# A change to a kernel

A Trainium2 kernel in raw Bass. Each change is traced through the code before it is run; then its result is given, and at the end why.

## The inputs

From the reference program:

~~~python
D_MODEL = 2048
BATCH = 1
SEQ = 256
DEPTH = 1
MIX_WIDTH = D_MODEL
POOL_WIDTH = MIX_WIDTH // 2
RWKV_WIDTH = MIX_WIDTH - POOL_WIDTH
POOL_WINDOWS = (2, 4, 8, 16)
N_POOL_GROUPS = len(POOL_WINDOWS)
POOL_GROUP = POOL_WIDTH // N_POOL_GROUPS
HEAD_SIZE = 64
N_RWKV_HEADS = RWKV_WIDTH // HEAD_SIZE
D_DECAY_LORA = 64
D_AAA_LORA = 64
D_MV_LORA = 32
D_GATE_LORA = 160
D_FF = 4 * D_MODEL
D_PLE = 256
NORM_EPS = 1e-6
GN_EPS = 64e-5
SHIFT_WIDTH = 3 * RWKV_WIDTH + D_DECAY_LORA + D_AAA_LORA + D_GATE_LORA
IN_WIDTH = POOL_WIDTH + SHIFT_WIDTH
GLA_HEADS = 4
GLA_DK = D_MODEL // 16
GLA_DV = D_MODEL // 8
GLA_GATE_RANK = 16
GLA_GATE_TAU = 16.0
GLA_CHUNK = 64
CONV_WIDTH = 4
NSA_HEADS = 8
NSA_KV_HEADS = 2
NSA_GROUP = NSA_HEADS // NSA_KV_HEADS
NSA_HEAD_DIM = 128
CMP_BLOCK = 32
CMP_STRIDE = 16
CMP_HIDDEN = 128
SEL_BLOCK = 64
SEL_TOPK = 16
WINDOW = 512
Q_BLOCK = 128
D_FF_2 = -(-8 * D_MODEL // (3 * 256)) * 256
EPS = 1e-6
NEG = -1e30
GLA_QK = GLA_HEADS * GLA_DK
def setup_inputs(seed=0):
    out = dict(first_inputs(seed))
    for name, value in second_inputs(seed + 1).items():
        if name != "x":
            out[name + "_2"] = value
    return out
def setup_inputs(seed=0):
    import zlib
    import numpy as np
    out = dict(_drawn_inputs(seed))
    spreads = {}
    factors = {'attn_norm': 3.089,
     'k_k': 6.054,
     'gn_g': 6.863,
     'gn_b': 6.575,
     'mlp_norm': 2.685,
     'ple_norm': 174.383,
     'attn_norm_g_2': 4.241,
     'gla_gate_w2_2': 3.24,
     'gla_gate_b_2': 64.0,
     'gla_norm_g_2': 6.719,
     'nsa_q_norm_g_2': 8.0,
     'nsa_kc_norm_g_2': 200.0,
     'nsa_ks_norm_g_2': 26.646,
     'nsa_kw_norm_g_2': 23.585,
     'cmp_k_pos_2': 8.0,
     'cmp_v_pos_2': 22.983,
     'ffn_norm_g_2': 12.669}
    for name, (base, spread) in spreads.items():
        noise = np.random.default_rng([zlib.crc32(name.encode()), seed]).standard_normal(out[name].shape)
        drawn = base * np.exp(spread * noise) if base else spread * noise
        out[name] = __import__('jax').numpy.asarray(drawn.astype(out[name].dtype))
    for name, factor in factors.items():
        out[name] = (out[name] * factor).astype(out[name].dtype)
    return out
~~~

## The kernel

This version passes the check below. Parts that the changes do not touch are left out, as marked.

~~~python
from contextlib import ExitStack
import numpy as np
import concourse.bass as bass
from concourse import mybir
F32 = mybir.dt.float32
ALU = mybir.AluOpType
ACT = mybir.ActivationFunctionType
AX = mybir.AxisListType.X
P = 128
T = 256
TT = T // P
D = 2048
KT = D // P
# ... lines 14 to 59 left out
    parts, at = constants(), 0
# ... lines 61 to 76 left out
SIGNALS = """
    w_used const_loaded zeroed rows_loaded norm_turned waup_loaded gup_loaded y_ready x_loaded sum_step
    out_stored w_low x_low rms_placed side_turned z_copied x1_low in_low head_sums wa_ready kk_squared head_acts
# ... lines 80 to 87 left out
    w_high x0_loaded x1_loaded n1_dve n1_act x1_high in_high wag_shifted lc_ready sd_ready gn_var gn_root
# ... lines 89 to 93 left out
def build(nc, inp, consts, out):
    ctx = ExitStack()
    places = {}
    def sbuf(name, shape, *r32_places):
        t = ctx.enter_context(nc.sbuf_tensor(name, shape, F32))
        at = nc.sbuf_base - 4 * int(np.prod(shape[1:]))
        places[name] = [(c, n, nc.alloc_sbuf_tensor_at(f"{name}_r{c}", [P, n], mybir.dt.float32r, offset=at + 4 * c))
                        for c, n in r32_places]
        return t
    def r32(ap, early=False):
        end = ap.offset + sum((n - 1) * step for step, n in list(ap.ap)[1:])
        known = places[ap.tensor.name]
        if ap.tensor.name == "arena":
            known = known[-EARLY:] if early else known[:-EARLY]
        for c, n, t in known:
            if c <= ap.offset and end < c + n:
                return bass.AP(tensor=t, offset=ap.offset - c, ap=[[n, P]] + [list(d) for d in ap.ap][1:])
    def high_of(ap, early=False):
        return r32(ap, early).bitcast(F32)
    xs = sbuf("xs", [P, TT, D])
    actT = sbuf("actT", [P, KT, T], (0, KT * T))
    ring = sbuf("ring", [P, 2, KT * CW], *((2048 * j, 2048) for j in range(8)))
# ... lines 116 to 125 stand in the diff
    R32_AT += [(SWL_AT, 56 * KT)]
    R32_AT += [(at // 8 * 8, n + 8) for at, n in ((Z_AT, 2048), (GA_AT, 2048))]
    EARLY = 2
    arena = sbuf("arena", [P, NA], *R32_AT)
    PS = ctx.enter_context(nc.psum_tensor("PS", [P, 8, 512], F32))
    S = {n: ctx.enter_context(nc.semaphore(n)) for n in SIGNALS.split()}
    def con(name):
        at, n = CONST_AT[name]
        return cst[:, at:at + n]
    def col(name, i=0):
        return pcol[:, COL[name] + i:COL[name] + i + 1]
    def split(v, dims):
        if len(dims) == 2:
            return v.rearrange("p (a b) -> p a b", a=dims[0])
        if len(dims) == 3:
            return v.rearrange("p (a b c) -> p a b c", a=dims[0], b=dims[1])
        if len(dims) == 4:
            return v.rearrange("p (a b c d) -> p a b c d", a=dims[0], b=dims[1], c=dims[2])
        return v
    def area(at, *dims):
        n = int(np.prod(dims))
        assert at + n <= NA, (at, dims)
        return split(arena[:, at:at + n], dims)
# ... lines 149 to 160 left out
    def unit_at(s, j):
        return ring[:, s, 2048 * j:2048 * (j + 1)]
    def half_at(s, q):
        return ring[:, s, 1024 * q:1024 * (q + 1)]
    def slot(s):
        return ring[:, s, :].rearrange("p (k n) -> p k n", k=KT)
    LO, HI = slice(0, C), slice(C, P)
    HALF = [LO, HI]
    ss, ms, sq, rs = (small[:, 2 * i:2 * i + 2] for i in range(4))
    gnm, gnv, gns = (small[:, 8 + 16 * i:24 + 16 * i] for i in range(3))
# ... lines 171 to 182 left out
    wag = area(AR_AT, KT, 288)
# ... lines 184 to 191 left out
    XH1, XL1 = ([unit_at(0, 2 * i + h).rearrange("p (k t) -> p k t", k=8) for h in range(2)] for i in range(2))
# ... lines 193 to 200 left out
    omu = small[:, 8:32]
# ... lines 202 to 208 left out
    bonus = zr
    Ytok = area(16 * ZW, TT, RW)
    waup = xflat[:, 0:RW]
    PW = T + 16
    ZP = xflat[:, RW:RW + HM * PW].rearrange("p (m t) -> p m t", m=HM)
    PB = [xflat[:, RW + HM * PW + i * PW:RW + HM * PW + (i + 1) * PW] for i in range(2)]
    SD = [area(SD_AT, HM, C), ring[:, 1, 0:HM * C].rearrange("p (m i) -> p m i", m=HM)]
    DIF = VM
    GT = area(B + 2048, HM, T)
    XN1 = area(B, TT, D)
    gain1 = small[:, 64:80]
    RB1 = area(AR_AT + 5632, T)
    chunk_sums = small[:, 56:64].rearrange("p (t c) -> p t c", t=TT)
    gain4 = small[:, 64:80]
    scaled_sums = small[:, 80:88].rearrange("p (t c) -> p t c", t=TT)
    rs_fin, rs_n4, rs_sq, rs_gate, rs_n5, scaled_ss = (small[:, 88 + 2 * i:90 + 2 * i] for i in range(6))
    SQ_AT = 26000
    square_out = area(SQ_AT, CW)
    diagonal = area(SQ_AT, TT, P)
    RB = con("levels")[:, 0:T]
    frow = area(25088, P)[0:16]
# ... lines 230 to 236 stand in the diff
    RQ = [area(8240 + 1024 * b, 4, T) for b in range(2)]
    pproj = area(8240, 4, 2, CW)
    ptok = area(AR_AT + 8192, TT, 256)
    pT = area(AR_AT + 8192, 2, T)
    fing = area(8240, 4, CW)
    TOK = {"n2": (HTH, HTL), "n3": (HTH, HTL), "n4": (XH, actT), "n5": (XH, HTL)}
    GC = 16 * (T + 3)
    ZG = area(0, 16, T + 3)
    LB = area(0, GH, T)
    WD = [area(1024 + 1024 * i, GH, T) for i in range(2)]
    Q1 = area(3072, GH, T)
    VTOK = area(0, TT, RW)
    KTOK = area(2048, TT, GH, GDK)
    GOQ = area(HTL_AT, 16, T)
    CV = area(GC + 4096, 16, T)
    OT = area(GC + 4096, TT, RW)
    XC = [area(10288 + 992 * i, CB, 31) for i in range(2)]
    actf = actT[:, :, :].rearrange("p k t -> p (k t)")
    gate_sb = split(actf[:, 3072:4096], (TT, CW))
    LRG, gates = area(16432, T), area(16688, TT, 24)
    LR = LRG[0:16]
    MX, SM, WT = (area(16736 + 48 * i, TT, 3, NH) for i in range(3))
    QSQ, KSQ = area(HTL_AT, 8, T), area(GC + 4096, 4, T)
# ... lines 260 to 263 left out
    SWH, SW = area(24064, KT, SWM), area(SWL_AT, KT, SWM)
# ... lines 265 to 269 left out
    GDEC = small[:, 8:8 + GH * NCH].rearrange("p (h c) -> p h c", h=GH)
# ... lines 271 to 280 left out
    PSW = [area(HIW_AT, 2, NH, P), area(XH_AT, 2, NH, T)]
# ... lines 282 to 285 left out
    HIO = [area(at, 1024) for at in (18944, 19968, HTL_AT, HTL_AT + 1024)]
# ... lines 287 to 291 left out
    def wcols(name, c0, n=CW, k0=0, nk=KT):
        return W[name].rearrange("(k p) n -> p k n", p=P)[:, k0:k0 + nk, c0:c0 + n]
    N_WAG, N_KRV, N_POOL, N_SMALL, N_OUT, N_F1, N_GATE = 0, 1, 7, 9, 10, 14, 46
    N_GLA, N_KCVC, N_KSVS, N_KWVW, N_GOQ, N_CMP, N_OUT2, N_REST2, N_F2, N_END = 50, 54, 55, 56, 57, 61, 62, 64, 66, 104
    F1_PARTS = 4
    F2_PARTS, F2_GROUPS = 3, 3
    F2_LAST = FF2 // CW - F2_PARTS * F2_GROUPS
    F2_N = 2 * F2_GROUPS + 4
    UNITS = {4: (0, 1, 2, 3), 3: (0, 1, 2), 2: (0, 2)}
    def used(n, i=None, per=2, unit=4):
        v = 4 * n + unit
        return v if i is None else i * (4 * per) + v
    def split_count(n, j, i=None, per=2):
# ... lines 305 to 307 left out
        return v if i is None else i * (4 * per) + v
# ... lines 309 to 311 left out
    def counts(units, j):
        q = units.index(j)
        return (units[q + 1] if q + 1 < len(units) else 4) - j
# ... lines 315 to 322 left out
    def _(sp):
        def load(n, dsts, srcs, i=None, per=2):
            for h in range(2):
                if n >= 2:
                    whole = n - 2 in (N_POOL, N_POOL + 1, N_SMALL)
                    sp.wait_ge(S["w_used"], used(n - 2, i, per, 4 if whole else 2 * (h + 1)))
                sp.dma_start(dsts[h], srcs[h]).then_inc(S[f"w_loaded{2 * (n % 2) + h}"], 16)
        def k_halves(n, name, c0, nc=CW, k0=0, nk=KT // 2, i=None, per=2, step=0, k_step=0):
# ... lines 331 to 340 left out
            load(n, dsts, srcs, i, per)
        def column_halves(n, name, c0, i=None, per=2, step=0):
            w = W[name].rearrange("(k p) n -> p k n", p=P)
            dsts, srcs = [], []
            for h in range(2):
                at = c0 + h * CW // 2
                dsts.append(ring[:, n % 2, 4096 * h:4096 * (h + 1)].rearrange("p (k n) -> p k n", k=KT))
                srcs.append(w[:, :, slice(at, at + CW // 2) if i is None else slice(i * step + at, i * step + at + CW // 2)])
            load(n, dsts, srcs, i, per)
# ... lines 350 to 360 left out
        for t, rows in enumerate(ROWS):
            at = 0
            for name, n in rows:
# ... lines 364 to 366 left out
                elif name == "mu_tail":
                    dst, src = prow[at:at + 1, t, 0:32], W["mu_shift"][26 * P:].unsqueeze(0)
                elif name == "r_k":
                    src = W["r_k"].rearrange("(r e) c -> r (e c)", e=2)
                elif name == "gla_conv_w_2":
# ... lines 372 to 376 left out
        def unit_load(n, j):
            if n > N_KRV:
                sp.wait_ge(S["w_used"], used(n - 1, unit=j + 1))
# ... lines 380 to 385 left out
            sp.dma_start(unit_at(1, j).rearrange("p (k n) -> p k n", k=8 if n < N_POOL else KT), src)\
# ... lines 387 to 389 left out
        sp.wait_ge(S["norm_turned"], KT // 2)
# ... lines 391 to 396 left out
        sp.wait_ge(S["w_used"], used(N_POOL + 1, unit=2))
        sp.dma_start(gup, W["g_up"][0:P]).then_inc(S["gup_loaded"], 16)
        sp.dma_start(gup2, W["g_up"][P:]).then_inc(S["gup_loaded"], 16)
        sp.wait_ge(S["w_used"], used(N_POOL + 1, unit=3))
# ... lines 401 to 403 left out
        sp.wait_ge(S["w_used"], used(N_SMALL))
        sp.dma_start(xs[:], xin).then_inc(S["x_loaded"], 16)
        for n in range(N_OUT + 1, N_F1):
            k_halves(n, "w_out", CW * (n - N_OUT))
        for i in range(F1_PARTS):
            for c in range(4):
                column_halves(N_F1 + c, "w_ffn_up", CW * c, i, 8, 4 * CW)
            for g in range(4):
                k_halves(N_F1 + 4 + g, "w_ffn_down", CW * g, i=i, per=8, k_step=KT)
        load_loop(N_GATE, 4, "w_ple_gate", 0)
        for i in range(2):
            for j in range(2):
                column_halves(N_GLA + j, "w_in_2", j * CW, i, step=2 * CW)
# ... lines 417 to 422 left out
        for n in range(N_OUT2, N_F2):
# ... lines 424 to 426 left out
        def ffn2_part(n, c0, groups, i=None):
            for m in range(groups):
                for j, name in enumerate(("w_gate_2", "w_up_2")):
                    column_halves(n + 2 * m + j, name, c0 + m * CW, i, F2_N, F2_GROUPS * CW)
            for g in range(4):
                k_halves(n + 2 * groups + g, "w_down_2", CW * g, k0=c0 // P, nk=(8, 4) if groups == 3 else 4,
                         i=i, per=F2_N, k_step=4 * F2_GROUPS)
        for i in range(F2_PARTS):
            ffn2_part(N_F2, 0, F2_GROUPS, i)
        ffn2_part(N_F2 + F2_PARTS * F2_N, F2_PARTS * F2_GROUPS * CW, F2_LAST)
# ... lines 437 to 441 left out
    def _(pe):
        def loaded(n, i=None):
            v = 16 * (n // 2 + 4)
            for h in range(2):
                pe.wait_ge(S[f"w_loaded{2 * (n % 2) + h}"], v if i is None else i * 16 + v)
        def rows_out(n, dst, m, k_tiles=KT, f0=0):
            for k in range(k_tiles):
                mm = pe.matmul(dst, slot(n % 2)[:, k, f0:f0 + m], actT[:, k, :], start=(k == 0), stop=(k == k_tiles - 1))
            return mm
        def chunk_rows(n, g, tiles=4):
            for f in range(tiles):
                mm = rows_out(n, half(g)[:, f, :], P, f0=f * P)
            return mm
        def three(dst, weights, tokens, first, last, early=False):
            (wh, wl), (xh, xl) = weights, tokens
            for q, (w, x) in enumerate(((wh, xh), (wh, xl), (wl, xh))):
                mm = pe.matmul(dst, r32(w, early), r32(x, early), start=first and q == 0, stop=last and q == 2)
            return mm
        def split_rows(n, g, tokens, i=None, per=2, fresh=None):
            xh, xl = tokens
            for j in range(4):
                pe.wait_ge(S["w_low"], split_count(n, j, i, per))
# ... lines 464 to 470 stand in the diff
                            pe.wait_ge(S["x_low"], XSPLIT[fresh] + 5 + k // 2)
                        c = slice(f * P, (f + 1) * P)
                        mm = three(pair[g][:, f, h * T:(h + 1) * T], (wh[:, k, c], wl[:, k, c]),
                                   (xh[:, k0 + k, :], xl[:, k0 + k, :]), k0 + k == 0, k0 + k == KT - 1)
                    if f:
                        mm.then_inc(S["w_used"], 1)
                    if fresh and j == 0 and f == (fresh == "n4"):
                        turn(fresh, 3)
        def turn(p, c):
            pe.wait_ge(S["sum_step"], CLOSES[p] + c + 1)
            banks = 2 if p == "n4" else 4
            for j in (2 * c, 2 * c + 1):
                if j >= banks:
                    pe.wait_ge(S["x_low"], XSPLIT[p] + j - banks + 1)
                for q in range(2):
                    for t in range(TT):
                        k = 2 * j + q
                        mm = pe.transpose(PS[:, 8 - banks + j % banks, q * T + t * P:q * T + (t + 1) * P],
                                          xs[:, t, k * P:(k + 1) * P], ident)
                mm.then_inc(S["norm_turned"], 1)
        def split_tokens(n, out, xh, xl, i=None, per=2, units=UNITS[4], ready=None, after=None):
            for q, j in enumerate(units):
# ... lines 493 to 499 stand in the diff
                        mm = three(out[:, t, :], (xh(x)[:, tok], xl(x)[:, tok]), (wh[:, k, :], wl[:, k, :]),
                                   x == 0, x == 4 * len(units) - 1)
                mm.then_inc(S["w_used"], counts(units, j))
                if after and q in after:
                    after[q]()
        def first_tokens():
            pe.wait_ge(S["const_loaded"], 32)
            pe.transpose(PS[:, 7, 0:16], arow, ident[0:16, 0:16]).then_inc(S["side_turned"], 1)
            for j in range(KT // 2):
                pe.wait_ge(S["x0_loaded" if j < 4 else "x1_loaded"], 16)
                if j == 7:
                    pe.wait_ge(S["n1_dve"], 1)
                for q in range(2):
                    for t in range(TT):
                        k = 2 * j + q
                        mm = pe.transpose(PS[:, j, q * T + t * P:q * T + (t + 1) * P], xs[:, t, k * P:(k + 1) * P], ident)
                mm.then_inc(S["norm_turned"], 1)
        def factors_over_rows(n):
            pe.wait_ge(S["rms_placed"], TT * (n + 1))
            for t in range(TT):
                mm = pe.matmul(PS[:, 4, t * P:(t + 1) * P], con("ones"), diagonal[:, t, :], start=True, stop=True)
# ... lines 521 to 523 left out
        def narrow(f, n):
            for k in range(KT):
# ... lines 526 to 530 left out
                mm = pe.matmul(half(0)[0:n, f, :], wag[:, k, f * P:f * P + n], actT[:, k, :], start=(k == 0), stop=(k == KT - 1))
# ... lines 532 to 540 left out
        def split_kr(n):
            pe.wait_ge(S["z_copied"], n)
            for j in range(4):
# ... lines 544 to 548 left out
                wh, wl = (a.rearrange("p (k n) -> p k n", k=8) for a in (high_at(u), unit_at(1, j)))
                for f in range(2):
                    for k in range(8):
                        c = slice(f * P, (f + 1) * P)
                        mm = three(pair[n % 2][:, f, h * T:(h + 1) * T], (wh[:, k, c], wl[:, k, c]),
                                   (XH1[j % 2][:, k, :], XL1[j % 2][:, k, :]), k0 + k == 0, k0 + k == KT - 1, True)
# ... lines 555 to 598 left out
        def pool_tile(q, half):
            u = 24 + q
            if half == 0:
# ... lines 602 to 604 left out
                elif q != 5:
                    pe.wait_ge(S["z_copied"], 7 + q if q < 5 else 8 + q)
            wh, wl = (a.rearrange("p (k n) -> p k n", k=KT) for a in (high_at(u), unit_at(1, q % 4)))
            for k in range(8 * half, 8 * half + 8):
                mm = three(PS[:, pool_bank(q), 0:T], (wh[:, k, :], wl[:, k, :]),
                           (XH1[half][:, k - 8 * half, :], XL1[half][:, k - 8 * half, :]), k == 0, k == KT - 1, True)
# ... lines 611 to 748 left out
        for i in range(F1_PARTS):
            if i == F1_PARTS - 1:
# ... lines 751 to 755 left out
            for c in range(4):
# ... lines 757 to 760 left out
                split_rows(N_F1 + c, c % 2, TOK["n2"], i, 8, fresh="n2" if i == c == 0 else None)
            for g in range(4):
# ... lines 763 to 766 left out
                if i == F1_PARTS - 1 and g == 1:
                    pe.wait_ge(S["side_copied"], 1)
                    pe.wait_ge(S["rs_ready"], 1)
                split_tokens(N_F1 + 4 + g, pair[g % 2], lambda k: XH[:, k, :], lambda k: actT[:, k, :], i, 8,
                             ready=(lambda q: pe.wait_ge(S["ffn1_low"], i * 4 + (q + 1))) if g == 0 else None,
                             after={0: lambda: turn("n3", g - 1)} if i == F1_PARTS - 1 and g else None)
# ... lines 773 to 782 left out
        for c in range(4):
            pe.wait_ge(S["sum_step"], SUM["gate"] + c - 1)
            split_tokens(N_GATE + c, pair[c % 2], lambda k: gh[:, k, :], lambda k: gl[:, k, :],
# ... lines 786 to 788 left out
        for c in range(4):
# ... lines 790 to 792 left out
            split_rows(N_GLA + c, c % 2, TOK["n4"], fresh="n4" if c == 0 else None)
            if c == 0:
                factors_over_rows(1)
        def half_unit(n, q):
            g, j, e = n % 2, q // 2, q % 2
            pe.wait_ge(S["w_low"], half_count(n, q))
            h, k0 = j // 2, j % 2 * 8 + 4 * e
            wh, wl = (a.rearrange("p (k n) -> p k n", k=4) for a in (HIH[q % 4], half_at(n % 2, q)))
            for f in range(2):
                c = slice(f * P, (f + 1) * P)
                for k in range(4):
                    dst, x = pair[g][:, f, h * T:(h + 1) * T], (XH[:, k0 + k, :], actT[:, k0 + k, :])
                    first, last = k0 + k == 0, k0 + k == KT - 1
                    if n in (N_KSVS, N_KWVW) and h == 1:
                        mm = three(dst, (x[0][:, c], x[1][:, c]), (wh[:, k, :], wl[:, k, :]), first, last)
                    else:
                        mm = three(dst, (wh[:, k, c], wl[:, k, c]), x, first, last)
            mm.then_inc(S["w_used" if e else "half_used"], 1)
        for n in range(N_KCVC, N_GOQ):
# ... lines 812 to 814 left out
            if n == N_KSVS:
                pe.wait_ge(S["w_low"], NARROW)
                for k in range(KT):
                    mm = three(PS[0:SWM, 4, 0:T], (SWH[:, k, :], SW[:, k, :]), (XH[:, k, :], actT[:, k, :]),
                               k == 0, k == KT - 1)
# ... lines 820 to 844 left out
        def gate_query(c, *units, between=None):
            n = N_GOQ + c
            for j in units:
# ... lines 848 to 964 left out
        def first_half(*qs):
            for q in qs:
# ... lines 967 to 969 left out
                pe.wait_ge(S["w_low"], half_count(n, q % 8))
# ... lines 971 to 974 left out
                wh, wl = (a.rearrange("p (k n) -> p k n", k=2) for a in (HIO[q % 4], half_at(n % 2, q % 8)))
                for k in range(2):
                    for t in range(TT):
                        x, tok = 2 * (q % 4) + k, slice(t * P, (t + 1) * P)
                        mm = three(first_sums[c][:, t, :], (XH2[:, x, tok], actT[:, x, tok]), (wh[:, k, :], wl[:, k, :]),
# ... lines 980 to 1020 left out
            for q, (s, kt) in enumerate(parts):
                g = g0 + q
                pe.wait_ge(S["pt_copied"], g + 1)
                if s == 2:
                    mm = pe.matmul(o, VCMP[:, kv, :], PTC[g % 4], start=False, stop=True)
                else:
                    mm = pe.matmul(o, VSW[:, s, kt, kv * DH:(kv + 1) * DH], PTR[g % 4], start=(q == 0), stop=False)
                mm.then_inc(S["pt_used"], 1)
                if q + 4 < len(parts):
                    turned(q + 4)
        pe.wait_ge(S["cs_read"], 2)
        pe.wait_ge(S["sum_step"], SUM["first2"] + 2)
        attention(0, 0, 8)
        attention(0, 1, 9)
        first_half(10, 11)
        attention(1, 0, 12)
        attention(1, 1, 13)
        first_half(14, 15)
        pe.wait_ge(S["att_out"], TT * KVH)
        for c in range(4):
            n = N_REST2 + c // 2
            if c >= 2:
# ... lines 1043 to 1049 stand in the diff
                        mm = three(pair[c % 2][:, t, :], (XH2[:, x, tok], actT[:, x, tok]), (wh[:, k, :], wl[:, k, :]),
                                   x == 8, x == KT - 1)
                mm.then_inc(S["w_used"], 1)
                if j % 2 == 0 and c:
                    turn("n5", c - 1)
        def ffn2_part(n, groups, silus, sums, i=None, per=F2_N):
            def at(v, step):
                return v if i is None else i * step + v
            units = UNITS[groups]
            for m in range(groups):
                if m == 0:
                    pe.wait_ge(S["sum_step"], at(sums - 1, 4))
                else:
                    pe.wait_ge(S["ffn2_scaled"], at(silus + m, F2_GROUPS))
                split_rows(n + 2 * m, 0, TOK["n5"], i, per, fresh="n5" if i == m == 0 else None)
                if i == m == 0:
                    factors_over_rows(2)
                if m == 0:
                    pe.wait_ge(S["sum_step"], at(sums, 4))
                else:
                    pe.wait_ge(S["ffn2_mul"], at(silus + m, F2_GROUPS))
                split_rows(n + 2 * m + 1, 1, TOK["n5"], i, per)
            for g in range(4):
# ... lines 1073 to 1076 left out
                split_tokens(n + 2 * groups + g, pair[g % 2], lambda k: HTH[:, k, :], lambda k: actT[:, k, :], i, per, units,
                             (lambda q: pe.wait_ge(S["ffn2_low"], at(silus + q + 1, F2_GROUPS))) if g == 0 else None)
        for i in range(F2_PARTS):
            ffn2_part(N_F2, F2_GROUPS, 0, SUM["ffn2"], i)
        ffn2_part(N_F2 + F2_PARTS * F2_N, F2_LAST, F2_PARTS * F2_GROUPS, SUM["ffn2"] + 4 * F2_PARTS)
    @block.scalar
    def _(act):
# ... lines 1084 to 1088 left out
        def copy(dst, src, scale=1.0):
            return act.activation(dst, src, ACT.Copy, scale=scale)
# ... lines 1091 to 1099 left out
        def scaled_squares(c):
            act.wait_ge(S["chunk_scaled"], c + 1)
            for t in range(TT):
                act.wait_ge(S["chunk_summed"], SUMMED["scaled"] - 8 + 2 * c + t)
                act.activation(square_out, xs[:, t, CW * c:CW * (c + 1)], ACT.Square,
                               accum_out=scaled_sums[:, t, c:c + 1]).then_inc(S["chunk_summed"], 1)
        def tokens_high(p, gain, c):
            banks = 2 if p == "n4" else 4
            for j in (2 * c, 2 * c + 1):
                act.wait_ge(S["norm_turned"], KT // 2 * NORMS[p] + j + 1)
                for q in range(2):
                    k = 2 * j + q
                    by = gain4[:, k:k + 1] if p == "n4" else col(gain, k)
                    ins = copy(r32(TOK[p][0][:, k, :]), PS[:, 8 - banks + j % banks, q * T:(q + 1) * T], by)
                ins.then_inc(S["x_high"], 1)
        def norm_chunk(p, gain, c):
            squares(p, c)
            tokens_high(p, gain, c)
        def high(n, js, i=None, per=2, units=UNITS[4], free=False):
            for j in js:
                if j % 2 == 0:
# ... lines 1121 to 1128 stand in the diff
        for j in range(1, KT // 2, 2):
            act.wait_ge(S["norm_turned"], j + 1)
            for q in range(2):
                k = 2 * j + q
                ins = copy(actT[:, k, :], PS[:, j, q * T:(q + 1) * T], gain1[:, k:k + 1])
            ins.then_inc(S["n1_act"], 1)
        act.activation(XN1[:, 0, :], xs[:, 0, :], ACT.Square, accum_out=ss[:, 0:1]).then_inc(S["chunk_summed"], 1)
        root("n1")
        for h in range(2):
            act.wait_ge(S["n1_dve"], 6 + h)
            copy(r32(XH1[h]), XN1[:, h, :].rearrange("p (k t) -> p k t", k=8)).then_inc(S["x1_high"], 1)
        def high1(n, *js):
            for j in js:
                u = 4 * (n - N_KRV) + j
                act.wait_ge(S[f"w_loaded{j}"], 16 * n)
                if high_free(u):
                    act.wait_ge(S["w_used"], high_free(u))
                copy(r32(high_at(u), True), unit_at(1, j)).then_inc(S["in_high"], 1)
        high1(1, 0, 1)
        act.wait_ge(S["side_turned"], 2)
        copy(pcol[:], PS[:, 5, 0:2 * P]).then_inc(S["z_copied"], 1)
# ... lines 1150 to 1157 left out
        def z_out(n):
            act.wait_ge(S["w_used"], used(n))
            at = (8, 12, 0, 4, 16, 20)[n - N_KRV]
            for i in range(4):
                z, mu = pair[n % 2][:, i % 2, i // 2 * T:(i // 2 + 1) * T], col("mu_shift", at + i)
                copy(Z[:, at + i, 1:ZW], z, omu[:, at + i:at + i + 1])
                ins = copy((VM if at < 16 else tmp1)[:, (at + i) % 8, :], z, mu)
# ... lines 1165 to 1176 left out
        for m in range(HM):
            copy(kk[:, m, :], zk[:, m, :], col("k_k", m))
# ... lines 1179 to 1202 left out
        copy(kk.rearrange("p m t -> p (m t)"), banks4).then_inc(S["head_acts"], 1)
        high1(6, 3)
        high1(7, 0)
        for g in range(2 * (NCH - 1)):
            c, m0 = g // 2, g % 2 * 4
            act.wait_ge(S["bk_turned"], g + 1)
            copy(BKtok(c)[:, m0:m0 + 4, :], PS[:, 4 + g % 4, :].rearrange("p (m j) -> p m j", m=4)).then_inc(S["bk_copied"], 1)
        def pool_in(q):
            act.wait_ge(S["w_used"], used(N_POOL + q // 4, unit=q % 4 + 1))
            copy(ZP[:, q, 16:PW], PS[:, pool_bank(q), 0:T]).then_inc(S["z_copied"], 1)
# ... lines 1213 to 1217 left out
        for g in range(4):
            act.wait_ge(S["d_turned"], g + 1)
            copy(Di[:, 2 * g:2 * g + 2].rearrange("p m c j -> p (m c j)"), PS[:, INV[g], :]).then_inc(S["d_ready"], 1)
        def place_v(c):
            act.wait_ge(S["v_turned"], c + 1)
            for e in range(2):
                h = HALF[1 - e]
                ins = copy(UV(c)[h, :, e, :], PS[h, 4 + c, :].rearrange("p (m i) -> p m i", m=HM))
# ... lines 1226 to 1231 left out
        for e in range(2):
            copy(G[HALF[e], :, e, :, 0:C], AR[HALF[e], :, :, 0:C]).then_inc(S["at_placed"], 1)
# ... lines 1234 to 1240 left out
        def mixer_high(q):
            copy(r32(XH[:, 4 * q:4 * q + 4, :]), actT[:, 4 * q:4 * q + 4, :]).then_inc(S["mixed_high"], 1)
        def pool_scaled(h):
            act.wait_ge(S["w_used"], used(N_SMALL, unit=1 + 3 * h))
            for m in range(4 * h, 4 * h + 4):
                copy(actT[:, m, :], PS[:, m // 2, m % 2 * T:(m % 2 + 1) * T], col("pool_scale", m)).then_inc(S["pool_out"], 1)
            act.wait_ge(S["pool_out"], 4 * h + 4)
            mixer_high(h)
        def gate_out(h):
            act.wait_ge(S["w_used"], used(N_SMALL, unit=2 + h))
            copy(GT[:, 4 * h:4 * h + 4, :].rearrange("p m t -> p (m t)"), banks4[:, 1024 * h:1024 * (h + 1)])\
                .then_inc(S["gate_copied"], 1)
        for c in range(NCH):
            act.wait_ge(S["u_ready"], c + 1)
            copy(UV(c)[LO, :, 0, :], PS[LO, 1, :].rearrange("p (m i) -> p m i", m=HM)).then_inc(S["u_placed0"], 1)
            if c < 3:
                pool_in(5 + c)
            if c < NCH - 1:
                act.wait_ge(S["sd_ready"], c + 1)
                copy(UV(c + 1)[LO, :, 0, :], SD[(c + 1) % 2][LO]).then_inc(S["s_placed0"], 1)
# ... lines 1261 to 1264 left out
            elif c == 2:
                group_root(0)
            if c % 2:
                t = c // 2
                act.wait_ge(S["y_ready"], c + 1)
                copy(Ytok[:, t, :].rearrange("p (m e i) -> p e m i", m=HM, e=2),
# ... lines 1271 to 1287 left out
        for i in range(F1_PARTS):
            for c in range(8):
                n = N_F1 + c
# ... lines 1291 to 1294 left out
                if i == F1_PARTS - 1:
                    if c == 0:
                        act.wait_ge(S["side_turned"], 3)
                        copy(pT.rearrange("p k t -> p (k t)"), PS[:, 4, :]).then_inc(S["side_copied"], 1)
# ... lines 1299 to 1301 left out
                if c < 4:
                    act.wait_ge(S["w_used"], used(n, i, 8))
                    act.activation(by_half(RQ[c % 2]), out_rows(c % 2), ACT.Relu).then_inc(S["ffn1_relu"], 1)
        for c in range(4):
            n = N_GATE + c
# ... lines 1307 to 1313 left out
            act.wait_ge(S["w_used"], used(n))
# ... lines 1315 to 1319 left out
        def high_half(n, *qs):
            for q in qs:
                if q % 4 == 0:
                    act.wait_ge(S[f"w_loaded{2 * (n % 2) + q // 4}"], 16 * (n // 2 + 4))
                if n == N_KCVC and q < 4:
                    act.wait_ge(S["w_used"], used(n - 1, unit=q // 2 + 1))
                elif q % 2:
# ... lines 1327 to 1329 left out
                copy(r32(HIH[q % 4]), half_at(n % 2, q)).then_inc(S["w_high"], 1)
        for c in range(4):
            n = N_GLA + c
# ... lines 1333 to 1343 left out
        def values_out(n):
            act.wait_ge(S["groups_read"], 10 + n - N_KSVS)
            for t in range(TT):
                ins = copy(VSW[:, n - N_KSVS, t], pair[n % 2][:, t, T:2 * T], rs_n4[:, t:t + 1])
# ... lines 1348 to 1356 left out
        act.wait_ge(S["w_used"], used(N_GLA + 3))
        copy(r32(SWH), SW).then_inc(S["w_high"], 1)
# ... lines 1359 to 1399 left out
        def v_copy(t):
            act.wait_ge(S["gv_turned"], t + 1)
            copy(VTOK[:, t, :], PS[:, 4 + 2 * t:6 + 2 * t, :].rearrange("p b n -> p (b n)")).then_inc(S["gkv_copied"], 1)
        def o_copy(t):
            act.wait_ge(S["go_ready"], 2 * t + 2)
            copy(OT[:, t, :], PS[:, 4:6, :].rearrange("p b n -> p (b n)")).then_inc(S["o_copied"], 1)
        act.wait_ge(S["gk_turned"], 1)
        copy(KTOK.rearrange("p t h d -> p (t h d)"), PS[:, 6:8, :].rearrange("p b n -> p (b n)")).then_inc(S["gkv_copied"], 1)
# ... lines 1408 to 1412 left out
        for i in range(2):
            copy(XC[i][:, :, 30:31], PS[:, 2, i * CB:(i + 1) * CB].unsqueeze(2)).then_inc(S["side_copied"], 1)
        act.wait_ge(S["nk_ready"], 2)
        o_copy(0)
        def o_root(t):
            act.wait_ge(S["gn_var"], TT + t + 1)
            act.activation(small[:, 32:36], small[:, 28:32], ACT.Sqrt).then_inc(S["gn_root"], 1)
        def high_first(*qs):
            for q in qs:
# ... lines 1422 to 1424 left out
                if q < 2:
                    act.wait_ge(S["w_used"], used(N_GOQ + 3))
                elif q < 4:
                    act.wait_ge(S["on_read"], 4)
                elif q % 2:
# ... lines 1430 to 1432 left out
                copy(r32(HIO[q % 4]), half_at(n % 2, q % 8)).then_inc(S["w_high"], 1)
# ... lines 1434 to 1440 left out
        def attention_high(t, kv):
            k = 8 + kv * GRP
            copy(r32(XH2[:, k:k + GRP, t * P:(t + 1) * P]), PS[:, kv, :].rearrange("p (h t) -> p h t", h=GRP))\
# ... lines 1444 to 1450 left out
        for i in range(4):
            act.wait_ge(S["on_read"], i + 1)
            copy(r32(XH2[:, 2 * i:2 * i + 2, :]), actT[:, 2 * i:2 * i + 2, :]).then_inc(S["gla_high"], 1)
        act.wait_ge(S["w_used"], used(N_CMP))
        for i in range(2):
            link(copy(HB[i][:, 0:1], PS[:, 3, i * 31 + 30:i * 31 + 31]))
# ... lines 1457 to 1462 left out
        copy(VCMP.rearrange("p v d -> p (v d)"), PS[0:NB, 3, P:P + KVH * DH]).then_inc(S["side_copied"], 1)
# ... lines 1464 to 1480 left out
        for kv in range(KVH):
            for s, kt in [(s, kt) for s in range(2) for kt in range(TT)] + [(2, 0)]:
                act.wait_ge(S["pt_ready"], g + 1)
                act.wait_ge(S["pt_used"], g - 3)
                if s == 2:
                    ins = copy(PTC[g % 4], PS[0:NB, PT_BANKS[g % 4], :])
                else:
                    ins = copy(PTR[g % 4], PS[:, PT_BANKS[g % 4], :])
# ... lines 1489 to 1495 left out
        act.wait_ge(S["w_used"], used(N_OUT2 + 1, unit=3))
        high(N_REST2, (1, 2, 3), free=True)
        for c in range(4):
# ... lines 1499 to 1502 left out
            elif c == 2:
                high(N_F2, (0, 1))
        high(N_F2, (2,))
        def ffn2_part(n0, groups, i=None, last=False):
            plan = [UNITS[4]] * (2 * groups) + [UNITS[groups]] * 4 + [UNITS[4]]
            for c, (units, after) in enumerate(zip(plan, plan[1:])):
                n = n0 + c
                high(n, units[-1:], i, F2_N, units)
# ... lines 1511 to 1513 left out
                if not (last and c == len(plan) - 2):
                    high(n + 1, after[:-1], i, F2_N, after)
# ... lines 1516 to 1518 left out
        for i in range(F2_PARTS):
            ffn2_part(N_F2, F2_GROUPS, i)
        ffn2_part(N_F2 + F2_PARTS * F2_N, F2_LAST, last=True)
    @block.vector
    def _(v):
# ... lines 1524 to 1537 left out
            for t in range(TT):
                v.tensor_scalar(diagonal[:, t, :], ident, factors[:, t:t + 1], None, ALU.mult).then_inc(S["rms_placed"], 1)
        def copy_rows(n, rows=RB):
            v.wait_ge(S["rb_turned"], n)
            link(v.tensor_copy(rows, PS[:, 4, 0:T]))
        def times_rows(dst, src, rows=RB):
            by = rows[0:dst.shape[0]]
            for n in reversed(dst.shape[1:-1]):
                by = by.unsqueeze(1).broadcast_to([by.shape[0], n] + list(by.shape[1:]))
            return v.tensor_tensor(dst, src, by, ALU.mult)
        def tokens_low(p, gain, c):
            banks = 2 if p == "n4" else 4
            th, tl = TOK[p]
            for j in (2 * c, 2 * c + 1):
                v.wait_ge(S["x_high"], XSPLIT[p] + j + 1)
                for q in range(2):
                    k = 2 * j + q
                    by = gain4[:, k:k + 1] if p == "n4" else col(gain, k)
                    ins = v.scalar_tensor_tensor(r32(tl[:, k, :]), PS[:, 8 - banks + j % banks, q * T:(q + 1) * T], by,
                                                 high_of(th[:, k, :]), ALU.mult, ALU.subtract)
                ins.then_inc(S["x_low"], 1)
        def low(n, js, i=None, per=2, units=UNITS[4]):
# ... lines 1560 to 1566 stand in the diff
                ins = v.tensor_tensor(xs[:, :, at], pair[g], xs[:, :, at], ALU.add)
            else:
                for t in range(TT):
                    ins = v.scalar_tensor_tensor(xs[:, t, at], pair[g][:, t], by[:, t:t + 1], xs[:, t, at], ALU.mult, ALU.add)
            ins.then_inc(S["sum_step"], 1)
        def columns(c):
            return slice(CW * c, CW * (c + 1))
        v.wait_ge(S["side_turned"], 1)
        v.tensor_copy(gain1, PS[:, 7, 0:16]).then_inc(S["n1_dve"], 1)
        v.wait_ge(S["n1_dve"], 1)
        for j in range(0, KT // 2, 2):
            v.wait_ge(S["norm_turned"], j + 1)
            for q in range(2):
                k = 2 * j + q
                ins = v.tensor_scalar(actT[:, k, :], PS[:, j, q * T:(q + 1) * T], gain1[:, k:k + 1], None, ALU.mult)
            ins.then_inc(S["n1_dve"], 1)
        link(v.tensor_tensor_reduce(out=XN1[:, 1, :], in0=xs[:, 1, :], in1=xs[:, 1, :], scale=1.0, scalar=0.0,
                                    op0=ALU.mult, op1=ALU.add, accum_out=ss[:, 1:2]))
        v.wait_ge(S["chunk_summed"], SUMMED["n1"])
        link(root("n1", v.tensor_scalar(ms, ss, 1.0 / D, EPS, ALU.mult, ALU.add), rs))
        place_diagonal(rs)
        copy_rows(1, RB1)
# ... lines 1589 to 1592 left out
        def low1(n, *js):
            for j in js:
                u = 4 * (n - N_KRV) + j
                v.wait_ge(S["in_high"], u + 1)
                w = unit_at(1, j)
                v.tensor_tensor(r32(w), w, high_of(high_at(u), True), ALU.subtract).then_inc(S["in_low"], 1)
        for h in range(2):
            v.wait_ge(S["x1_high"], h + 1)
            v.tensor_tensor(r32(XL1[h]), XN1[:, h, :].rearrange("p (k t) -> p k t", k=8), high_of(XH1[h]), ALU.subtract)\
# ... lines 1602 to 1605 left out
        v.wait_ge(S["w_used"], used(N_WAG))
# ... lines 1607 to 1611 left out
        v.tensor_tensor(DIF[:, 0:2, :], Z[:, 24:26, 0:T], Z[:, 24:26, 1:ZW], ALU.subtract)
        link(v.tensor_tensor(DIF[0:32, 2, :], Z[0:32, 26, 0:T], Z[0:32, 26, 1:ZW], ALU.subtract))
# ... lines 1614 to 1654 left out
        for m in range(HM):
            ins = v.tensor_scalar(tmp1[:, m, :], ga[:, m, :], 1.0, col("k_a", m), ALU.subtract, ALU.mult)
# ... lines 1657 to 1706 left out
        for lv in range(len(LEVELS)):
# ... lines 1708 to 1719 left out
            elif lv in (1, 3):
# ... lines 1721 to 1725 left out
        def group_squares(t):
# ... lines 1727 to 1730 left out
            link(v.tensor_tensor(y, y, along(gnm, C), ALU.subtract))
# ... lines 1732 to 1740 left out
        for c in range(NCH):
# ... lines 1742 to 1747 left out
            elif c == 2:
# ... lines 1749 to 1763 left out
        def mixer_low(q):
            v.wait_ge(S["mixed_high"], q + 1)
            x = actT[:, 4 * q:4 * q + 4, :]
            v.tensor_tensor(r32(x), x, high_of(XH[:, 4 * q:4 * q + 4, :]), ALU.subtract).then_inc(S["sum_step"], 1)
# ... lines 1768 to 1784 left out
        for c in range(4):
# ... lines 1786 to 1789 left out
            add_out(used(N_OUT + c), c % 2, columns(c))
        for i in range(F1_PARTS):
            for c in range(8):
                n = N_F1 + c
# ... lines 1794 to 1798 left out
                if i == F1_PARTS - 1:
                    if c == 4:
                        v.wait_ge(S["side_turned"], 3)
                        g4 = COL["attn_norm_g_2"]
                        v.tensor_tensor(gain4, PS[:, 5, 0:16], pcol[:, g4:g4 + KT], ALU.mult).then_inc(S["rs_ready"], 1)
                    if c > 4:
                        tokens_low("n3", "ple_norm", c - 5)
                if 1 <= c <= 4:
                    v.wait_ge(S["ffn1_high"], i * 4 + c)
                    tiles = slice(4 * (c - 1), 4 * c)
                    v.tensor_tensor(r32(actT[:, tiles]), RQ[(c - 1) % 2], high_of(XH[:, tiles]), ALU.subtract).then_inc(S["ffn1_low"], 1)
                low(n + 1, (0, 1, 2), i, 8)
                if c >= 4:
                    add_out(used(n, i, 8), c % 2, columns(c - 4), rs_sq)
        def scale_residual(c):
            v.wait_ge(S["fing_loaded"], 16)
            v.wait_ge(S["norm_turned"], KT // 2 * NORMS["n4"] + 2 * c + 2)
# ... lines 1816 to 1818 left out
        for c in range(4):
            n, r = N_GATE + c, xs[:, :, columns(c)]
# ... lines 1821 to 1831 left out
        def low_half(n, *qs):
            for q in qs:
                v.wait_ge(S["w_high"], half_count(n, q))
                u = half_at(n % 2, q)
                v.tensor_tensor(r32(u), u, high_of(HIH[q % 4]), ALU.subtract).then_inc(S["w_low"], 1)
# ... lines 1837 to 1847 left out
        def group_out(c):
            n = N_GLA + c
            v.wait_ge(S["w_used"], used(n))
# ... lines 1851 to 1853 left out
        for c in range(4):
            n = N_GLA + c
# ... lines 1856 to 1872 left out
            elif c < 3:
# ... lines 1874 to 1880 left out
        def keys_out(n):
            v.wait_ge(S["w_used"], used(n))
# ... lines 1883 to 1890 left out
        def level_diffs(*levels):
            for n in levels:
# ... lines 1893 to 1895 left out
                v.tensor_tensor(halves(WD[n % 2], w, 0), ref, first, ALU.subtract)
                v.tensor_tensor(halves(WD[n % 2], w, 1), halves(LB, w, 1), ref, ALU.subtract).then_inc(S["level_diff"], 1)
# ... lines 1898 to 1915 left out
        def gate_query(c):
            v.wait_ge(S["w_used"], used(N_GOQ + c))
# ... lines 1918 to 1934 left out
        v.wait_ge(S["w_high"], NARROW)
        v.tensor_tensor(r32(SW), SW, high_of(SWH), ALU.subtract).then_inc(S["w_low"], 1)
# ... lines 1937 to 1953 left out
        link(v.scalar_tensor_tensor(LB, LB, 0.0, Q1, ALU.min, ALU.subtract))
# ... lines 1955 to 1958 left out
        v.tensor_tensor(K4.rearrange("p h (c j) -> p (h c) j", c=NCH), along(lbf[:, :, C - 1], C), lbf, ALU.subtract)\
# ... lines 1960 to 2019 left out
        om, ov, osq = small[:, 24:28], small[:, 28:32], small[:, 32:36]
        oj = area(XH_AT + 2048, GH, GDV)
        def low_first(*qs):
            for q in qs:
                n = N_OUT2 + q // 8
                v.wait_ge(S["w_high"], half_count(n, q % 8))
                u = half_at(n % 2, q % 8)
                v.tensor_tensor(r32(u), u, high_of(HIO[q % 4]), ALU.subtract).then_inc(S["w_low"], 1)
# ... lines 2028 to 2080 left out
        def attention_low(t, kv):
            v.wait_ge(S["att_high"], t * KVH + kv + 1)
            k = 8 + kv * GRP
            v.tensor_tensor(r32(actT[:, k:k + GRP, t * P:(t + 1) * P]), PS[:, kv, :].rearrange("p (h t) -> p h t", h=GRP),
                            high_of(XH2[:, k:k + GRP, t * P:(t + 1) * P]), ALU.subtract).then_inc(S["att_out"], 1)
# ... lines 2086 to 2096 left out
        def mixed_low(i):
            v.wait_ge(S["gla_high"], i + 1)
            x = slice(2 * i, 2 * i + 2)
            v.tensor_tensor(r32(actT[:, x, :]), actT[:, x, :], high_of(XH2[:, x, :]), ALU.subtract).then_inc(S["gla_low"], 1)
# ... lines 2101 to 2159 left out
        for c in range(4):
# ... lines 2161 to 2164 left out
            elif c == 2:
                low(N_F2, (0, 1))
            add_out(4 * N_REST2 + 2 * c + 2, c % 2, columns(c))
        low(N_F2, (2,))
        def ffn2_part(n0, groups, muls, i=None, last=False):
# ... lines 2170 to 2172 left out
            for c, (units, after) in enumerate(zip(plan, plan[1:])):
                n = n0 + c
                low(n, units[-1:], i, F2_N, units)
# ... lines 2176 to 2179 left out
                if c % 2 == 0 and 2 <= c <= 2 * groups:
# ... lines 2181 to 2183 left out
                    v.tensor_tensor(r32(actT[:, tiles]), RQ[1], high_of(HTH[:, tiles]), ALU.subtract).then_inc(S["ffn2_low"], 1)
                if not (last and c == len(plan) - 2):
                    low(n + 1, after[:-1], i, F2_N, after)
                if c < 2 * groups and c % 2 == 0:
                    if i == c == 0:
                        copy_rows(3)
                    v.wait_ge(S["w_used"], used(n, i, F2_N))
                    times_rows(by_half(RQ[0]), out_rows(0)).then_inc(S["ffn2_scaled"], 1)
                elif c < 2 * groups:
                    v.wait_ge(S["w_used"], used(n, i, F2_N))
                    v.wait_ge(S["ffn2_silu"], at(muls + c // 2 + 1))
                    v.tensor_tensor(by_half(RQ[1]), out_rows(1), by_half(RQ[0]), ALU.mult).then_inc(S["ffn2_mul"], 1)
                elif c >= 2 * groups:
                    g = c - 2 * groups
                    add_out(used(n, i, F2_N), g % 2, columns(g), rs_n5)
        for i in range(F2_PARTS):
            ffn2_part(N_F2, F2_GROUPS, 0, i)
        ffn2_part(N_F2 + F2_PARTS * F2_N, F2_LAST, F2_PARTS * F2_GROUPS, last=True)
    @block.gpsimd
    def _(pool):
# ... lines 2204 to 2211 left out
        pool.wait_ge(S["w_used"], used(N_KRV + 3))
# ... lines 2213 to 2223 left out
        for m in range(HM):
# ... lines 2225 to 2233 left out
            link(pool.tensor_tensor(ZP[:, m, 16:PW], src[:, 16:PW], ZP[:, m, 16:PW], ALU.subtract))
# ... lines 2235 to 2238 left out
        for i in range(F1_PARTS):
            for c in range(4):
                pool.wait_ge(S["ffn1_relu"], i * 4 + (c + 1))
                r = RQ[c % 2]
                pool.tensor_tensor(r32(XH[:, 4 * c:4 * c + 4]), r, r, ALU.mult)
                pool.tensor_tensor(r, r, r, ALU.mult).then_inc(S["ffn1_high"], 1)
        pool.wait_ge(S["ffn1_low"], 4 * F1_PARTS)
# ... lines 2246 to 2253 left out
        pool.wait_ge(S["w_used"], used(N_GLA - 1))
# ... lines 2255 to 2278 left out
        for i in range(F2_PARTS):
            for m in range(F2_GROUPS):
                pool.wait_ge(S["ffn2_mul"], i * F2_GROUPS + (m + 1))
                pool.tensor_tensor(r32(HTH[:, 4 * m:4 * m + 4]), RQ[1], one, ALU.mult).then_inc(S["ffn2_high"], 1)
        for m in range(F2_LAST):
            pool.wait_ge(S["ffn2_mul"], F2_PARTS * F2_GROUPS + m + 1)
            pool.tensor_tensor(r32(HTH[:, 4 * m:4 * m + 4]), RQ[1], one, ALU.mult).then_inc(S["ffn2_high"], 1)
# ... lines 2286 to 2307 left out
~~~

## The check

Each version is built for the chip and then run in the instruction-level simulator with its race detector on. The run must end, and the outputs must be finite and agree with the reference within bounds. A version can fail by a data race, a semaphore race, a deadlock, NaN or inf, wrong values, a read of memory that it has not written, or a refusal by the build. The simulator fills memory that was never written with NaN and refuses most reads of bytes that still belong to an earlier tile.

## Change 1, to the kernel above

~~~diff
--- before.py
+++ after.py
@@ -116,10 +116,11 @@
     GLAMASK_AT = CONST_AT["glamask"][0]
     cst = sbuf("cst", [P, GLAMASK_AT])
     pcol = sbuf("pcol", [P, 2 * P])
-    small = sbuf("small", [P, 104])
+    small = sbuf("small", [P, 132])
     NA = 26560
     HIW_AT, XH_AT, HTH_AT, HTL_AT = 16896, 12336, 0, 4144
-    R32_AT = [(HIW_AT + 2048 * j, 2048) for j in range(4)] + [(at, KT * T) for at in (XH_AT, HTH_AT, HTL_AT)]
+    WIDE_AT = 16448
+    R32_AT = [(HIW_AT + 2048 * j, 2048) for j in range(4)] + [(WIDE_AT + 2112 * j, 2112) for j in range(4)] + [(at, KT * T) for at in (XH_AT, HTH_AT, HTL_AT)]
     Z_AT = 16 * (T + 1)
     GA_AT, A_AT = 27 * (T + 1) + 3 * 2048, 27 * (T + 1) + 5 * 2048
     SWL_AT = 25088
@@ -230,7 +231,16 @@
     arow = frow
     gup, gup2 = ring[:, 1, 2048:3072], ring[0:32, 1, 3072:4096]
     poolw = ring[:, 1, 4096:6144].rearrange("p (q n) -> p q n", q=8)
-    HIW = [area(HIW_AT + 2048 * j, 2048) for j in range(4)]
+    def high_home(n, i, j):
+        if N_F1 <= n < N_GATE:
+            part = (i or 0) + (n - N_F1) // 8
+        elif n >= 1000:
+            part = (i or 0) + (n - N_F2) // F2_N
+        elif N_GATE <= n < N_GLA:
+            part = 0
+        else:
+            return area(HIW_AT + 2048 * j, 2048)
+        return area(WIDE_AT + 2112 * j + 16 * part, 2048)
     HIH = [area(HIW_AT + 1024 * j, 1024) for j in range(4)]
     XH = area(XH_AT, KT, T)
     HTH, HTL = area(HTH_AT, KT, T), area(HTL_AT, KT, T)
@@ -464,7 +474,7 @@
                 h, k0 = j // 2, j % 2 * 8
                 if fresh and j < 2:
                     pe.wait_ge(S["x_low"], XSPLIT[fresh] + 4 + 2 * j)
-                wh, wl = (a.rearrange("p (k n) -> p k n", k=8) for a in (HIW[j], unit_at(n % 2, j)))
+                wh, wl = (a.rearrange("p (k n) -> p k n", k=8) for a in (high_home(n, i, j), unit_at(n % 2, j)))
                 for f in range(2):
                     for k in range(8):
                         if fresh and j == 1 and f == 0 and k in (4, 6):
@@ -493,7 +503,7 @@
                 pe.wait_ge(S["w_low"], split_count(n, j, i, per))
                 if ready is not None:
                     ready(q)
-                wh, wl = (a.rearrange("p (k n) -> p k n", k=4) for a in (HIW[j], unit_at(n % 2, j)))
+                wh, wl = (a.rearrange("p (k n) -> p k n", k=4) for a in (high_home(n, i, j), unit_at(n % 2, j)))
                 for k in range(4):
                     for t in range(TT):
                         x, tok = 4 * q + k, slice(t * P, (t + 1) * P)
@@ -1043,7 +1053,7 @@
                 pe.wait_ge(S["sum_step"], SUM["out2"] + c - 1)
             for j in (2 * (c % 2), 2 * (c % 2) + 1):
                 pe.wait_ge(S["w_low"], split_count(n, j))
-                wh, wl = (a.rearrange("p (k n) -> p k n", k=4) for a in (HIW[j], unit_at(n % 2, j)))
+                wh, wl = (a.rearrange("p (k n) -> p k n", k=4) for a in (high_home(n, i, j), unit_at(n % 2, j)))
                 for k in range(4):
                     for t in range(TT):
                         x, tok = 8 + j % 2 * 4 + k, slice(t * P, (t + 1) * P)
@@ -1121,8 +1131,8 @@
                     v = 16 * (n // 2 + 4)
                     act.wait_ge(S[f"w_loaded{2 * (n % 2) + j // 2}"], v if i is None else i * (8 * per) + v)
                 if not free:
-                    act.wait_ge(S["w_used"], used(n - 1, i, per, j + 1))
-                copy(r32(HIW[j]), unit_at(n % 2, j)).then_inc(S["w_high"], counts(units, j))
+                    act.wait_ge(S["w_used"], used(n - 1, i, per, min(j + 2, 4) if n == N_GLA else j + 1))
+                copy(r32(high_home(n, i, j)), unit_at(n % 2, j)).then_inc(S["w_high"], counts(units, j))
         act.dma_start(cst[:, 0:2 * P], consts[:, 0:2 * P]).then_inc(S["const_loaded"], 16)
         act.dma_start(arow, W["attn_norm"].rearrange("(r c) -> r c", c=P)).then_inc(S["const_loaded"], 16)
         act.wait_ge(S["n1_dve"], 1)
@@ -1560,7 +1570,7 @@
             for j in js:
                 v.wait_ge(S["w_high"], split_count(n, j, i, per) + (counts(units, j) - 1))
                 u = unit_at(n % 2, j)
-                v.tensor_tensor(r32(u), u, high_of(HIW[j]), ALU.subtract).then_inc(S["w_low"], counts(units, j))
+                v.tensor_tensor(r32(u), u, high_of(high_home(n, i, j)), ALU.subtract).then_inc(S["w_low"], counts(units, j))
         def add_out(w, g, at, by=None):
             v.wait_ge(S["w_used"], w)
             if by is None:
~~~

### Trace

**1. The hunks in order.**
- `small` grows from 104 to 132 floats.
- `WIDE_AT = 16448` adds four r32 windows of 2112 floats to `R32_AT`.
- `HIW` is replaced by `high_home(n, i, j)`, which picks a place from n and i.
- `split_rows` reads its high weights at `high_home(n, i, j)`.
- `split_tokens` does the same.
- The second out-projection loop does the same, with its local `n` and an `i`.
- `high` writes `high_home(n, i, j)`, and its wait becomes `min(j + 2, 4)` when n is `N_GLA`.
- `low` subtracts `high_home(n, i, j)`.

**2. `small`.** Growth is 28 floats, 112 bytes per partition. The total cannot be formed, because `GLAMASK_AT` comes from a left-out line. No printed slice uses columns from 104 up, so nothing new is read there. 528 bytes is not a multiple of 32. How the builder places the arena after it is not printed, so nothing rests on it.

**3. Do the windows resolve in `r32`?** A high block covers 2048 floats.
- j=0, part 0: 16448 to 18495. The HIW window 16896 to 18943 fails `c <= ap.offset`; the new window 16448 to 18559 holds it.
- j=1, part 0: 18560 to 20607. HIW 0 ends too early and HIW 1 starts too late; the new window matches.
- j=3, part 4: 16448 + 6336 + 64 = 22848, last element 24895. Its window is 22784 to 24895, and `end < c + n` holds.

`EARLY` still takes the last two entries, which are appended afterwards. The largest address is below `NA` = 26560. Parts 0 to 4 all fit.

**4. What does `high_home` give in each phase?** The constants are N_F1 = 14, N_GATE = 46, N_GLA = 50, N_F2 = 66.
- N_OUT, 10 to 13: the old HIW place.
- F1, 14 to 21 with i from 0 to 3: `part = i + (n - 14)//8`, which is i.
- The lookahead at c=7 uses n+1 = 22: part i+1.
- Gate, 46 to 49 with i None: part 0.
- `n >= 1000` is never met, since the F2 units start at 66 and end below 104. F2 falls to the old place on every engine, for every i. That branch is dead, without harm.
- The out loop uses n = 64 or 65, again the old place. Its `i` is already bound by the earlier `for i in range(F1_PARTS)` in the same function, and its value does not matter there.

**5. Can old and new places collide at entry to F1?** Window j=0 overlaps HIW 0. Window j=1 (18560 on) overlaps HIW 0 and HIW 1, and windows 2 and 3 likewise overlap HIW j-1 and j. The write waits `used(n - 1, i, per, j + 1)`, so units 0 to j of N_OUT+3 have been consumed; PE takes units in ascending order and MATMULs complete in program order. Covered. The new low bytes, 16448 to 16895, lie above `XH` (12336 to 16431). `LRG`, `gates` and `MX` are second-layer uses. Mixer areas with unseen addresses cannot be checked there.

**6. Exit to GLA.** HIW 0 (16896 to 18943) overlaps gate windows 0 and 1, so unit 1 of N_GATE+3 must also be finished. `min(j + 2, 4)` asks for 2, 3, 4, 4, which covers windows j and j+1. HIW 3 ends at 25087 and meets only window 3. The count of 4 for j=2 needs unit 3 of N_GATE+3, whose high copy is expected earlier in ACT's queue, though that line is left out. No printed line makes a cycle.

**7. Within F1, do writer and readers agree?** For i=0, c=0, PE's `split_rows(14, ..., 0, 8)` reads part 0. DVE's `low(n + 1, (0, 1, 2), i, 8)` at c=0 has n+1 = 15, part 0, and PE reads 15 with i=0, part 0. At i=0, c=7 DVE handles 22 with i=0: part 1. PE next reads N_F1 with i=1: part 1 + 0 = 1. They agree, and likewise at i=1 and i=2. Each window j is disjoint from the others, so the shift by 16 needs only unit j of the preceding weight.

**8. The last trip: i=3, c=7.** DVE runs `low(22, (0, 1, 2), 3, 8)` with no guard on the printed line. Which unit is that? `w_loaded` in `high` would be 16·(11+4) + 3·64 = 432, and for n=46 it is 16·(23+4) = 432. So 22 with i=3 is N_GATE, in ring slot 0 both ways. Its home is part 3 + (22 − 14)//8 = 4, that is 16448 + 2112j + 64.

PE consumes that weight through `split_tokens(N_GATE + c, pair[c % 2], ...)` at c=0. The rest of the call is left out, but its neighbours treat these units as absolute, `used(n)` with no i, and for any call with i None part is 0: 16448 + 2112j. Writer and reader differ by 64 floats for j = 0, 1, 2. The ACT call is in left-out lines 1299 to 1301; DVE's subtraction is at part 4 regardless. Were ACT to write part 0, DVE would still subtract at part 4, so either way the split is inconsistent.

**9. What does PE get?** For j=0 it reads 16448 to 18495. Floats 16512 to 18495 hold the first 1984 elements of the gate weights, displaced by 64; the first 64 floats are leftovers of parts 0 to 3. As rows of 512 columns, each weight column from 64 up is the one 64 to its left. The low half in the ring is correct for the unshifted weights, so high plus low no longer reconstructs the weights for three quarters of the contraction in output chunk 0. `HI` and `LO` are r32 data everywhere, and every byte was written earlier, so no NaN arises.

**10. Is that read a race instead?** PE waits `w_low`, raised by DVE after `w_high` from ACT, so both precede the read. The next ACT write, n=47 at part 0, waits `used(46, unit j + 1)`, after PE's read. The leftovers are ordered by the earlier chain. No unordered pair appears, and semaphore counts are unchanged.

**11. Does unit 3 or chunk 1 to 3 suffer?** From c=0 on, ACT and DVE calls inside the gate loop carry absolute n, so part 0 matches on all sides. Only units 0 to 2 of N_GATE are hit, but that is 512 columns of the PLE gate logits, with displaced weights of full size; these enter the residual stream and everything after.

**12. Weighing.** Space, windows, overlap waits and counts close. The handover from F1 to the gate does not: it is written under (22, 3), part 4, and read under (46, None), part 0, on every schedule. The forecast is finite, ordered, wrong numbers.

Verdict before the run: it gives wrong values (chance of passing: 5 in 100).

### Result

The version read memory that it had not written, or went out of bounds.

~~~text
RuntimeError: Attempt to read data for sbuf tensor arena_r16896_58 (id: 22) accessed memory that's potentially conflicting with
  - arena_r16448_62 (line 100, 
~~~

## Trying a fix

The message names a read through `arena_r16896` that meets `arena_r16448`. Step 3 of the trace resolved whole blocks only. `copy(r32(high_home(n, i, j)), ...)` starts at 16448, so it writes through the new window, but `three` calls `r32` on slices. In `split_rows`, j=0, part 0, k=2 starts at 16448 + 512 = 16960 and ends at 17087. `r32` returns the first fitting window, the older 16896 one. The four windows added to `R32_AT` set this off by overlapping the old four. Every slice needs the window its block was written through; one window over both sets, 16448 to 25087, gives that without changing a call. Behind it lies step 8's handover: (22, 3) is part 4 and (46, None) part 0. Gate must use part `F1_PARTS`.

~~~diff
--- before.py
+++ after.py
@@ -121,5 +121,5 @@
     HIW_AT, XH_AT, HTH_AT, HTL_AT = 16896, 12336, 0, 4144
     WIDE_AT = 16448
-    R32_AT = [(HIW_AT + 2048 * j, 2048) for j in range(4)] + [(WIDE_AT + 2112 * j, 2112) for j in range(4)] + [(at, KT * T) for at in (XH_AT, HTH_AT, HTL_AT)]
+    R32_AT = [(WIDE_AT, HIW_AT + 4 * 2048 - WIDE_AT)] + [(at, KT * T) for at in (XH_AT, HTH_AT, HTL_AT)]
     Z_AT = 16 * (T + 1)
     GA_AT, A_AT = 27 * (T + 1) + 3 * 2048, 27 * (T + 1) + 5 * 2048
@@ -238,5 +238,5 @@
             part = (i or 0) + (n - N_F2) // F2_N
         elif N_GATE <= n < N_GLA:
-            part = 0
+            part = F1_PARTS
         else:
             return area(HIW_AT + 2048 * j, 2048)
~~~

Whole blocks and slices of both homes now resolve to one tensor, so ownership cannot differ. Gate writes and reads all sit at part 4; its last float is 24895, inside the window. At the exit the blocks 18624, 20736 and 22848 still overlap only the old block below and their own, which `min(j + 2, 4)` covers. Counts and space are unchanged. The remaining risk is a left-out use of floats 16448 to 16895 during F1 or the gate. Chance of passing: 85 in 100.

The patched version passed the check.

The run confirms that both hunks together pass; the patched version was not run on a chip. One window settles the refusal without moving a byte or changing a wait, so for that fault the hunk only quiets the check. The gate hunk does change addresses, to those that the printed `low` call of the last F1 trip uses, but no run tested it alone. "Gate writes and reads all sit at part 4" guesses at left-out calls' arguments. The branch `n >= 1000` stays dead, so F2 keeps the old home.

## Why change 1 failed

The rule is that bytes belong to the tensor they were last written through, and that most reads, the one refused here among them, have to use that tensor, even among aliases; it is read from the message and the check's clause. Before the change the four high windows were disjoint and each old block filled one, so a whole block and any slice of it found the same tensor.

For this fault only the checker is seen to object. By the Trainium skill's page on SBUF, an engine operand is one start address with steps, so the tensor's name does not move the access. Printed waits order it: PE's on `w_low` and the one on `w_high` in `low` put the read after the write, and the one on `w_used` in `high` puts the next write after the read unless a left-out call passes `free`. The gate handover is different: there the addresses themselves disagreed.

The trace in hindsight. Step 3 went wrong. It tested whole blocks of 2048 floats ("the new window matches") and took that for every access, though `three` calls `r32` on slices of one `k`. Steps 5 and 6 computed overlaps of the two homes but tested them for order only, and step 12 closed "windows". Its forecast of finite, wrong numbers was false: the simulator refused a read first. Step 9 also misuses two names: `HI` and `LO` are slices of 0 to `P` in the code, not the halves of a weight.

Passing the k=2 slice of `split_rows` through the loop in `r32`, beside the whole block that `high` writes, would have shown two tensors for one set of bytes. Step 8's second fault holds by the printed arithmetic; the message neither confirms nor denies it, and the patched version lacks it.

To carry over. When a change adds aliased tensors over a region that already has some, write down which tensor the lookup returns for each phase's write and read, slices as well as whole blocks; a region with two names needs checking under the simulator's ownership rule as well as for order.
